# A change to a kernel

A Trainium2 kernel in raw Bass. Each change is traced through the code before it is run; then its result is given, and at the end why.

## The inputs

From the reference program:

~~~python
D_MODEL = 1024
BATCH = 1
SEQ = 512
DEPTH = 1
N_META = 16
SSM_WIDTH = 1024
SSM_GROUP = 16
SSM_GROUPS = SSM_WIDTH // SSM_GROUP
SSM_STATE = 64
DT_MIN = 1e-3
DT_MAX = 1e-1
HGRN_WIDTH = 1024
HGRN_HEAD_DIM = 128
HGRN_HEADS = HGRN_WIDTH // HGRN_HEAD_DIM
HGRN_CHUNK = 16
D_FF = 2816
CONV_WIDTH = 3
EPS = 1e-6
IN_COLS = SSM_WIDTH + 4 * HGRN_WIDTH + 2 * D_MODEL
GRID_W = 64
N_MEM = 256
HEAD_DIM = 64
NA_HEADS = 6
NA_WIDTH = NA_HEADS * HEAD_DIM
NA_WIN_ROWS = 8
NA_WIN_COLS = 16
RW_HEADS = 6
RW_WIDTH = RW_HEADS * HEAD_DIM
DECAY_LORA = 64
AAA_LORA = 64
GATE_LORA = 128
MEM_HEADS = 4
MEM_WIDTH = MEM_HEADS * HEAD_DIM
N_BRANCH = 3
N_EXPERTS = 16
EC_CAPACITY = 2
EXPERT_FF = 2 * D_MODEL
RMS_EPS = 1e-6
GN_EPS = 64e-5
IN_WIDTHS = (NA_WIDTH, NA_WIDTH, NA_WIDTH, RW_WIDTH, RW_WIDTH, RW_WIDTH, DECAY_LORA, AAA_LORA, GATE_LORA, MEM_WIDTH, D_MODEL, D_MODEL, D_MODEL)
D_IN = sum(IN_WIDTHS)
_drawn_inputs = setup_inputs
def setup_inputs(seed=0):
    out = dict(first_inputs(seed))
    for name, value in second_inputs(seed + 1).items():
        if name != "x":
            out[name + "_2"] = value
    return out
def setup_inputs(seed=0):
    import zlib
    import numpy as np
    out = dict(_drawn_inputs(seed))
    spreads = {}
    factors = {'ssm_lambda_re': 64.0,
     'ssm_b_re': 3.042,
     'ssm_b_im': 3.367,
     'ssm_c_re': 3.165,
     'ssm_c_im': 3.294,
     'hgrn_norm_g': 4.797,
     'ffn_norm_g': 2.764,
     'conv_b': 4.631,
     'norm_mix_g_2': 3.333,
     'norm_mem_g_2': 8.0,
     'na_rpb_2': 32.689,
     'rw_mu_w_2': 25.702,
     'rw_w2_2': 2.913,
     'rw_a0_2': 3.421,
     'rw_k_k_2': 55.52,
     'rw_k_a_2': 5.349,
     'rw_ln_g_2': 44.136,
     'rw_ln_b_2': 58.128,
     'norm_ffn_g_2': 11.905,
     'norm_final_g_2': 7.766}
    for name, (base, spread) in spreads.items():
        noise = np.random.default_rng([zlib.crc32(name.encode()), seed]).standard_normal(out[name].shape)
        drawn = base * np.exp(spread * noise) if base else spread * noise
        out[name] = jnp.asarray(drawn.astype(out[name].dtype))
    for name, factor in factors.items():
        out[name] = (out[name] * factor).astype(out[name].dtype)
    return out
~~~

## The kernel

This version passes the check below. Parts that the changes do not touch are left out, as marked.

~~~python
from contextlib import ExitStack
import itertools
import numpy as np
import concourse.bass as bass
from concourse import mybir
P = 128
ALU = mybir.AluOpType
ACT = mybir.ActivationFunctionType
F32 = mybir.dt.float32
X = mybir.AxisListType.X
D_MODEL = 1024
KT = D_MODEL // P
SEQ = 512
# ... lines 14 to 19 left out
def opener(nc, ctx, stage):
# ... lines 21 to 30 left out
    def sb(name, shape, dt=F32):
        return ctx.enter_context(nc.sbuf_tensor(f"{stage}_{name}", shape, dt))
    def ps(name, shape):
        return ctx.enter_context(nc.psum_tensor(f"{stage}_{name}", shape, F32))
    def sem(name):
        sems.append(nc.alloc_semaphore(f"{stage}_{name}", num=own[0] + len(sems)))
        return sems[-1]
# ... lines 38 to 40 left out
    nc.tensor.matmul(to, w_high, x_low, start=start, stop=False)
    nc.tensor.matmul(to, w_low, x_high, start=False, stop=False)
    return nc.tensor.matmul(to, w_high, x_high, start=False, stop=stop)
def project_chain(nc, stage, steps, out_dram, x_raw, x_high, x_low, gain, gain_dram, sq_sum, w_next, w_next_high, w_next_low,
# ... lines 45 to 51 left out
    slots = [(n, j) for n in range(len(steps)) for j in range(per_step)]
# ... lines 53 to 56 left out
    with ExitStack() as ctx:
        sb, ps, sem = opener(nc, ctx, stage)
# ... lines 59 to 102 left out
        with nc.Block() as block:
            @block.sync
            def _(sp):
                for g, (n, j) in enumerate(slots):
# ... lines 107 to 117 left out
                    if g == 2 * per_step:
                        sp.dma_start(gain[:], gain_dram).then_inc(gain_loaded, 16)
# ... lines 120 to 143 left out
            def _(act):
# ... lines 145 to 160 left out
                for g, (n, j) in enumerate(slots):
# ... lines 162 to 183 left out
                    if goes_to == "out":
# ... lines 185 to 189 left out
                        for k in range(nm * j, nm * j + nm):
                            nc.scalar.activation(x_high[:, k], res[:, k], ACT.Copy, scale=gain[:, k:k + 1]).then_inc(
# ... lines 192 to 201 left out
            def _(dve):
# ... lines 203 to 217 left out
                for g, (n, j) in enumerate(slots):
# ... lines 219 to 236 left out
                    elif epilogue == "gate_add":
                        nc.vector.tensor_tensor(flat(gate[:, s]), y_of(s), flat(gate[:, s]), ALU.mult).then_inc(gated, 1)
                        dve.wait_ge(gated, sum(steps[i][2] == "gate_add" for i, _ in slots[:g + 1]))
# ... lines 240 to 266 left out
def conv_gated_ffn(nc, stage, x_dram, x_high, x_low, sq_sum, w, w_high, w_low, w_up_dram, conv_w_dram, conv_b_dram, w_down_dram,
# ... lines 268 to 272 left out
    FT = w_up_dram.shape[0] // (2 * P)
# ... lines 274 to 276 left out
    items = FT + pieces
    with ExitStack() as ctx:
        sb, ps, sem = opener(nc, ctx, stage)
# ... lines 280 to 312 left out
        def loads_of(n):
            if n < FT:
                return 32 * (n // 2)
            return 32 * (FT // 2 - 1) + 16 * ((n - FT) // 2 + 1)
# ... lines 317 to 320 left out
        with nc.Block() as block:
# ... lines 322 to 381 left out
            def _(act):
                act.dma_start(conv_w[:], conv_w_dram).then_inc(conv_loaded, 16)
                act.dma_start(conv_b[:], conv_b_dram).then_inc(conv_loaded, 16)
                def split_w_high(n):
                    s = n % 2
                    if n >= 2:
                        act.wait_ge(w_loaded[s], loads_of(n))
# ... lines 389 to 503 left out
COLS = CHUNKS
def in_and_s5_weights(nc, stage, x_dram, gain_dram, w_dram, lam_dram, b_dram, c_dram, d_dram, eye_dram, ident_dram, ident,
# ... lines 506 to 508 left out
    with ExitStack() as ctx:
        sb, ps, sem = opener(nc, ctx, stage)
# ... lines 511 to 518 left out
        gain = sb("gain", [P, KT])
# ... lines 520 to 573 left out
        with nc.Block() as block:
            @block.sync
            def _(sp):
                sp.dma_start(gain[:], gain_dram).then_inc(gain_loaded, 16)
# ... lines 578 to 663 left out
            def _(act):
                def split_x_high(k):
                    act.wait_ge(x_loaded[k], 16)
                    nc.scalar.activation(x_high[:, k], x_raw[:, k], ACT.Copy, scale=gain[:, k:k + 1]).then_inc(
# ... lines 668 to 938 left out
def s5_tail(nc, stage, u_dram, ident, wbt, toep, ca, s_mag, table, out_dram):
    GROUPS = 8
    with ExitStack() as ctx:
        sb, ps, sem = opener(nc, ctx, stage)
        u = sb("u", [P, SSM_GROUPS, COLS])
        mags = sb("mags", [P, PAIRS, COLS])
        part = sb("part", [P, 2, 2, 4, COLS])
# ... lines 946 to 966 left out
        with nc.Block() as block:
# ... lines 968 to 1047 left out
            def _(dve):
# ... lines 1049 to 1054 left out
                for m in range(KT):
# ... lines 1056 to 1061 left out
                    for r in (RE, IM):
                        nc.vector.tensor_tensor(part[:, r], v, turns[r], ALU.mult).then_inc(part_ready, 1)
# ... lines 1064 to 1066 left out
                    nc.vector.tensor_tensor(turned_in[:, RE], part[:, RE, RE], part[:, IM, IM], ALU.add).then_inc(turned_ready, 1)
                    nc.vector.tensor_tensor(turned_in[:, IM], part[:, RE, IM], part[:, IM, RE], ALU.subtract).then_inc(
# ... lines 1069 to 1078 left out
                    for r in (RE, IM):
                        nc.vector.tensor_tensor(part[:, r], scanned[:], turns[r], ALU.mult).then_inc(back_ready, 1)
# ... lines 1081 to 1090 left out
def hgrn2(nc, stage, p_dram, lb_dram, gain_dram, ident_dram, mask_dram, out_dram, x_high, x_low, x_scale, w_dram, gates_dram):
# ... lines 1092 to 1096 left out
    RING = 3 * per_tile
# ... lines 1098 to 1101 left out
    with ExitStack() as ctx:
        sb, ps, sem = opener(nc, ctx, stage)
# ... lines 1104 to 1116 left out
        before = sb("before", [P, 2, HCHUNKS])
# ... lines 1118 to 1121 left out
        gain = sb("gain", [P, 1])
        ident = sb("ident", [P, P])
# ... lines 1124 to 1204 left out
        with nc.Block() as block:
# ... lines 1206 to 1364 left out
            def _(dve):
# ... lines 1366 to 1416 left out
                def chain(n):
# ... lines 1418 to 1425 left out
                    for j in range(per_tile):
# ... lines 1427 to 1429 left out
                        if c == 0:
                            nc.vector.tensor_copy(states[:, g % RING], kv).then_inc(state_ready, 1)
# ... lines 1432 to 1502 left out
            def _(pe):
                def turn(n):
# ... lines 1505 to 1511 left out
                    nc.tensor.transpose(bank[0:m, 0, P:2 * P], v[:, h, span(i)], ident[:]).then_inc(turn_made, 1)
# ... lines 1513 to 1556 left out
                def turn_back(n):
# ... lines 1558 to 1561 left out
                    nc.tensor.transpose(bank[:, 1, 0:m], o_scaled[0:m, n % 2], ident[0:m, 0:m]).then_inc(back_made, 1)
# ... lines 1563 to 1609 left out
RING = 4
AHEAD = 3
def attentions(nc, stage, na_dram, mem_q_dram, mem_kv_dram, bias_dram, ident_dram, y_rw, w_dram, x_high, x_low, w, w_high, w_low):
# ... lines 1613 to 1620 left out
    with ExitStack() as ctx:
        sb, ps, sem = opener(nc, ctx, stage)
# ... lines 1623 to 1628 left out
        ident = sb("ident", [P, P])
# ... lines 1630 to 1633 left out
        weights = sb("weights", [P, 2, 2, P])
# ... lines 1635 to 1671 left out
        with nc.Block() as block:
            @block.sync
            def _(sp):
                sp.dma_start(v["na"][:], na_dram[2 * NA_WIDTH:].rearrange("(c p) t -> p c t", p=P)).then_inc(v_loaded, 16)
                sp.dma_start(ident[:], ident_dram).then_inc(ident_loaded, 16)
# ... lines 1677 to 1688 left out
            def _(pe):
                def turn_values(j):
                    kind, t, part = v_tiles[j]
# ... lines 1692 to 1758 left out
            def _(dve):
# ... lines 1760 to 1764 left out
                def soften(n):
                    kind, c, t = pairs[n]
                    dve.wait_ge(scores_made, n + 1)
                    if n >= RING:
                        dve.wait_ge(p_turn_made, n - RING + 1)
                    raw = bank[:, 2 * (n % 2):2 * (n % 2) + 2, 0:KEYS]
                    if kind == "na":
                        if t == 0:
                            dve.wait_ge(bias_loaded[c], 16)
                        nc.vector.scalar_tensor_tensor(s[:, n % RING], raw, HEAD_DIM ** -0.5, bias[:, 2 * c:2 * c + 2, t],
                                                       ALU.mult, ALU.add).then_inc(scores_ready, 1)
                    else:
                        nc.vector.tensor_scalar(s[:, n % RING], raw, HEAD_DIM ** -0.5, None, ALU.mult).then_inc(scores_ready, 1)
                    dve.wait_ge(scores_ready, n + 1)
                    nc.vector.tensor_reduce(low[:, n], s[:, n % RING], X, ALU.max, negate=True).then_inc(low_ready, 1)
                def weigh(n):
# ... lines 1781 to 1787 left out
                    for e in range(2):
                        nc.vector.tensor_scalar(weights[:, n % 2, e], ident[:], inverse[:, n, e:e + 1], None, ALU.mult).then_inc(
# ... lines 1790 to 1828 left out
            def _(act):
                for dst, part in ((q["na"], 0), (k["na"], 1)):
                    act.dma_start(dst[:], na_dram[part * NA_WIDTH:(part + 1) * NA_WIDTH].rearrange(
# ... lines 1832 to 1836 left out
                for j, (kind, t, part) in enumerate(v_tiles):
                    act.wait_ge(v_turn_made, j + 1)
                    nc.scalar.copy(v_tok[:, j, 0:CT[kind] * P], bank[:, 6 + j % 2, 0:CT[kind] * P]).then_inc(v_turn_ready, 1)
                def exponentials(n):
                    act.wait_ge(low_ready, n + 1)
                    for e in range(2):
                        nc.scalar.activation(s[:, n % RING, e], s[:, n % RING, e], ACT.Exp, bias=low[:, n, e:e + 1],
# ... lines 1844 to 1901 left out
FRONT_TILES = (3 * NA_WIDTH + 3 * RW_WIDTH + 2 * P + MEM_WIDTH + 3 * D_MODEL) // P
# ... lines 1903 to 1906 left out
def front(nc, stage, h_dram, gains_dram, w_dram, par_dram, mu_l_dram, lora_dram, ident_dram, x_high, x_low, scale, ident, ar, bh,
          kh, v, bonus, ends, lat_g, x_dram, p_dram):
    K, T = D_MODEL, SEQ
    N = RW_X * T
    tiles = FRONT_UPTO
    with ExitStack() as ctx:
        sb, ps, sem = opener(nc, ctx, stage)
# ... lines 1914 to 2010 left out
        with nc.Block() as block:
            @block.sync
            def _(sp):
                sp.dma_start(gains[:], gains_dram).then_inc(gains_loaded, 16)
                for n in range(tiles):
# ... lines 2016 to 2019 left out
                    if n == 1:
                        for dst, src in ((par, par_dram), (mu_l, mu_l_dram), (lora, lora_dram)):
                            sp.dma_start(dst[:], src).then_inc(par_loaded, 16)
                        sp.dma_start(ident[:], ident_dram).then_inc(ident_loaded, 16)
# ... lines 2024 to 2205 left out
            def _(dve):
# ... lines 2207 to 2263 left out
                def mix(to, j, mu, d, parts, mixed):
                    dve.wait_ge(parts, RW_X * (d + 1))
# ... lines 2266 to 2391 left out
def rwkv7(nc, stage, ar, bh, kh, v, bonus, ends, lat_g, ident, par_dram, g2_dram, masks_dram, eyes_dram, x_high, x_low, scale,
# ... lines 2393 to 2399 left out
    with ExitStack() as ctx:
        sb, ps, sem = opener(nc, ctx, stage)
# ... lines 2402 to 2485 left out
        out_made = sem("out_made")
# ... lines 2487 to 2499 left out
        def place(s, d):
# ... lines 2501 to 2522 left out
        with nc.Block() as block:
# ... lines 2524 to 2539 left out
            def _(act):
# ... lines 2541 to 2556 left out
                def memory(i):
# ... lines 2558 to 2567 left out
                    if i == 12:
                        act.wait_ge(consts_ready, 6)
                        act.wait_ge(mem_sum_made, 1)
                        nc.scalar.activation(mem_scale[:], bank[:, 0, 0:TM], ACT.Ln, bias=eps[:, 1:2], scale=1.0 / D_MODEL).then_inc(
# ... lines 2572 to 2585 left out
                def parts(g):
# ... lines 2587 to 2608 left out
                for g in range(G):
# ... lines 2610 to 2612 left out
                    if g >= 1:
                        parts(g - 1)
# ... lines 2615 to 2634 left out
                parts(G - 1)
# ... lines 2636 to 2659 left out
            def _(pe):
# ... lines 2661 to 2684 left out
                def turn(g, x):
# ... lines 2686 to 2694 left out
                    for j, a in enumerate((bh[:, d, x, at], kh[:, d, x, at], v[:, d, x, at], ar[:, d, x, 0, at])):
                        last = nc.tensor.transpose(bank[:, TURN_BANK[x], j * P:(j + 1) * P], a, ident[:])
# ... lines 2697 to 2836 left out
                for s in range(1, RSTEPS):
                    for d in range(2):
                        chunk, j, at = place(s, d)
# ... lines 2840 to 2868 left out
            def _(dve):
# ... lines 2870 to 3002 left out
                def rest(s, d):
                    _, j, at = place(s, d)
# ... lines 3005 to 3036 left out
                for x in range(RW_X):
                    dve.wait_ge(var_rooted, x + 1)
                    nc.vector.tensor_tensor(y[:, x], y[:, x], sq[:, x], ALU.mult).then_inc(tail, 1)
                    dve.wait_ge(tail, count + 2 * x + 1)
                    nc.vector.scalar_tensor_tensor(y[:, x], y[:, x], par[:, LN_G, x:x + 1], bonus[:, x], ALU.mult,
                                                   ALU.add).then_inc(tail, 1)
                    dve.wait_ge(tail, count + 2 * x + 2)
                    dve.wait_ge(gate_made, x + 1)
# ... lines 3045 to 3051 stand in the diff
    first_k = [sum(BRANCH_K[:b]) for b in range(3)]
    tiles = 2 * KT
    with ExitStack() as ctx:
        sb, ps, sem = opener(nc, ctx, stage)
        m_high = sb("m_high", [P, KT, T], F32R)
# ... lines 3057 to 3062 left out
        gain = sb("gain", [P, KT])
# ... lines 3064 to 3078 left out
        acc_ready = sem("acc_ready")
        squared = sem("squared")
        sq_added = sem("sq_added")
        xg_ready = sem("xg_ready")
        one_ready = sem("one_ready")
        routed = sem("routed")
# ... lines 3085 to 3091 stand in the diff
            @block.sync
            def _(sp):
                for g in range(tiles):
                    if g >= 3:
                        sp.wait_ge(w_ready, g - 2)
                    if g >= 2:
# ... lines 3098 to 3103 left out
                    if g == 2:
                        sp.dma_start(gain[:], gain_dram).then_inc(small_loaded, 16)
                        sp.dma_start(router[:], router_dram).then_inc(small_loaded, 16)
                    if 0 <= g - KT + 2 < KT:
                        m = g - KT + 2
                        sp.dma_start(acc[:, m], xv[:, m]).then_inc(acc_loaded[m], 16)
# ... lines 3110 to 3118 stand in the diff
                    if g >= 1:
                        pe.wait_ge(w_ready, g)
                    if g >= 2:
                        pe.wait_ge(gated_ready, g - 1)
                    for k, b in enumerate(branch_of):
                        done = three_passes(nc, bank[:, 3 * (g % 2) + b], w_high[:, g % 2, k], w_low[:, g % 2, k], x_high[:, k],
# ... lines 3125 to 3138 left out
                def route(m):
                    pe.wait_ge(xg_ready, m + 1)
                    at = P // ROUTER_GROUPS * (m % ROUTER_GROUPS)
                    last = nc.tensor.matmul(bank[at:at + P // ROUTER_GROUPS, 6], router[:, m], xg[:, m], start=(m < ROUTER_GROUPS),
# ... lines 3143 to 3158 left out
            def _(act):
# ... lines 3160 to 3175 left out
                for g in range(KT, tiles):
# ... lines 3177 to 3182 left out
                    nc.scalar.activation(sq[:, m % 2], acc[:, m], ACT.Square).then_inc(squared, 1)
                    nc.scalar.activation(xg[:, m], acc[:, m], ACT.Copy, scale=gain[:, m:m + 1]).then_inc(xg_ready, 1)
                act.wait_ge(routed, KT)
                nc.scalar.copy(router_parts[:], bank[:, 6]).then_inc(parts_ready, 1)
            @block.vector
            def _(dve):
# ... lines 3189 to 3216 left out
                for g in range(KT, tiles):
# ... lines 3218 to 3230 left out
                    nc.vector.tensor_tensor(acc[:, m], bank[:, 3 * (g % 2)], acc[:, m], ALU.add).then_inc(acc_ready, 1)
                dve.wait_ge(squared, KT)
                dve.wait_ge(sq_added, KT - 1)
                nc.vector.tensor_tensor(sq_sum[:], sq_sum[:], sq[:, (KT - 1) % 2], ALU.add).then_inc(sq_added, 1)
                dve.wait_ge(sums_made, 1)
                nc.vector.tensor_copy(square_sums[:], bank[:, 7, 0:TT]).then_inc(parts_ready, 1)
# ... lines 3237 to 3243 stand in the diff
    HALF = 512
    FC = EXPERT_FF // HALF
    FT = HALF // P
    RING = 7
    BATCH = 4
    BATCHES = EXPERTS // BATCH
    CHUNKS_ALL = EXPERTS * FC
    WIDE = BATCH * CAPACITY
    GROUP = P // 4
    with ExitStack() as ctx:
        sb, ps, sem = opener(nc, ctx, stage)
        ring = ctx.enter_context(nc.sbuf_tensor(f"{stage}_ring", [P, RING, FT * D_MODEL], F32, align_bytes=1024))
        z_high = sb("z_high", [P, TT, D_MODEL], F32R)
# ... lines 3257 to 3263 stand in the diff
        token_scale = sb("token_scale", [P, TT])
        eps = sb("eps", [P, 1])
        logits = sb("logits", [P, TT, EXPERTS])
        high = sb("high", [P, TT])
        affinity = sb("affinity", [P, TT, EXPERTS])
# ... lines 3269 to 3274 stand in the diff
        xe = xg[:].rearrange("p k t -> p (k t)").rearrange("p (b k n) -> p b k n", b=2, k=KT)
        sq = ring[:, 0].rearrange("p (k t) -> p k t", k=KT)
        scale = ring[:, 1, 0:T]
        sums = ring[:, 2, 0:T]
        left, chosen, ones = sg[0:EXPERTS, 0], sg[0:EXPERTS, 1], router_parts[0:EXPERTS, :]
# ... lines 3280 to 3283 left out
        slot_loaded = [sem(f"slot_loaded{s}") for s in range(RING)]
# ... lines 3285 to 3303 left out
        out_made = sem("out_made")
# ... lines 3305 to 3316 left out
            return 0 if e == EXPERTS - 1 and q % 2 else 5
        parts = (gate_dram, up_dram, down_dram)
        items = []
        for n in range(CHUNKS_ALL + 1):
            if n < CHUNKS_ALL:
# ... lines 3322 to 3349 stand in the diff
                sp.wait_ge(stored, 16 * KT)
            @block.tensor
            def _(pe):
                for t in range(TT):
                    last = nc.tensor.matmul(bank[:, 0, t * EXPERTS:(t + 1) * EXPERTS], router_parts[:, t * P:(t + 1) * P], select[:],
                                            start=True, stop=True)
                last.then_inc(logits_made, 1)
                def turn_tokens(n):
# ... lines 3358 to 3360 left out
                    for j in range(4):
                        last = nc.tensor.transpose(bank[:, 2 + n % 4, j * P:(j + 1) * P],
                                                   xg[:, 4 * h + j, t * P:(t + 1) * P], ident[:])
# ... lines 3364 to 3367 left out
                for t in range(TT):
                    last = nc.tensor.transpose(bank[0:EXPERTS, 1, t * P:(t + 1) * P], affinity[:, t], ident[:])
# ... lines 3370 to 3373 left out
                for t in range(TT):
                    last = nc.tensor.transpose(bank[:, 0, t * EXPERTS:(t + 1) * EXPERTS], chosen[:, t * P:(t + 1) * P],
                                               ident[0:EXPERTS, 0:EXPERTS])
                last.then_inc(place_turned, 1)
                pe.wait_ge(z_tok_ready, 2 * TT)
                def gather(b, v):
                    to = 4 + v if b == 0 else 7
                    if b >= 1:
                        pe.wait_ge(scatter_ready, BATCH * (b - 1) + v + 1)
                    for j in range(2):
                        k = 2 * v + j
                        for t in range(TT):
                            if k == 0 and t % 2 == 0:
                                pe.wait_ge(hot_ready, 2 * b + t // 2 + 1)
                            for part in (z_low, z_high):
                                last = nc.tensor.matmul(bank[:, to, j * WIDE:(j + 1) * WIDE], part[:, t, k * P:(k + 1) * P],
                                                        hot_r[b % 2][:, t],
                                                        start=(t == 0 and part is z_low),
                                                        stop=(t == TT - 1 and part is z_high))
                    last.then_inc(xe_made, 1)
                def hidden(n, half):
                    e, s = n // FC, n % 2
                    if half == 0:
                        if n % (BATCH * FC) == 0:
                            pe.wait_ge(xe_ready, BATCH * (e // BATCH + 1))
# ... lines 3399 to 3412 stand in the diff
                def turn(n):
                    s = n % 2
                    pe.wait_ge(act_ready, n + 1)
                    if n >= 2:
                        pe.wait_ge(act_t_ready, n - 1)
                    for j in range(FT):
                        at = s * FT * CAPACITY + j * CAPACITY
                        last = nc.tensor.transpose(bank[:, 2, at:at + CAPACITY], sg[0:CAPACITY, s, j * P:(j + 1) * P],
                                                   ident[0:CAPACITY, 0:CAPACITY])
# ... lines 3422 to 3437 stand in the diff
                    pe.wait_ge(weighted, e + 1)
                    if e >= 1:
                        pe.wait_ge(xe_ready, min(BATCH * BATCHES, BATCH + e))
                        pe.wait_ge(scatter_ready, e)
                    for t in range(TT):
                        last = nc.tensor.transpose(bank[:, 7, t * P:(t + 1) * P],
                                                   hot_aff[:, e % 2, t].rearrange("p h s -> p (h s)"), ident[:])
                    last.then_inc(scatter_made, 1)
                def combine(e, q):
# ... lines 3447 to 3454 left out
                    for h in range(2):
                        last = nc.tensor.matmul(bank[:, part_bank(e, q) + h], ye[64 * h:64 * h + 64, e % 2, q * P:(q + 1) * P],
                                                scatter[64 * h:64 * h + 64, e % 2, :], start=True, stop=True)
                    last.then_inc(part_made, 1)
                for v in range(BATCH):
                    gather(0, v)
                pe.wait_ge(xe_ready, BATCH)
                for n in range(CHUNKS_ALL + 1):
                    e, c = n // FC, n % FC
                    if n < CHUNKS_ALL:
# ... lines 3465 to 3467 left out
                    if n < CHUNKS_ALL:
# ... lines 3469 to 3471 left out
                    if n < CHUNKS_ALL and c == 2:
                        turn_scatter(e)
                    if n < CHUNKS_ALL and c == 3 and e // BATCH + 1 < BATCHES:
                        gather(e // BATCH + 1, e % BATCH)
# ... lines 3476 to 3493 left out
            def _(act):
# ... lines 3495 to 3500 left out
                nc.scalar.activation(token_scale[:], square_sums[:], ACT.Ln, bias=eps[:, 0:1], scale=1.0 / D_MODEL).then_inc(scale_log, 1)
# ... lines 3502 to 3512 left out
                def take(b, v):
                    act.wait_ge(xe_made, BATCH * b + v + 1)
                    nc.scalar.copy(xe[:, b % 2, 2 * v:2 * v + 2], bank[:, 4 + v if b == 0 else 7].rearrange(
                        "p (k n) -> p k n", k=2)).then_inc(xe_ready, 1)
                def silu(n):
# ... lines 3518 to 3520 left out
                    nc.scalar.activation(sg[0:CAPACITY, n % 2], bank[0:CAPACITY, n % 2], ACT.Silu).then_inc(silu_ready, 1)
                def turned(n):
                    s = n % 2
                    act.wait_ge(act_turned, n + 1)
                    if n >= 2:
                        act.wait_ge(out_made, n - 1)
                    nc.scalar.copy(act_t[:, s].rearrange("p j n -> p (j n)"),
                                   bank[:, 2, s * FT * CAPACITY:(s + 1) * FT * CAPACITY]).then_inc(act_t_ready, 1)
                def turned_scatter(e):
# ... lines 3530 to 3532 left out
                    nc.scalar.copy(scatter[:, e % 2], bank[:, 7]).then_inc(scatter_ready, 1)
                for v in range(BATCH):
                    take(0, v)
                for n in range(CHUNKS_ALL + 1):
# ... lines 3537 to 3539 left out
                    if n < CHUNKS_ALL:
                        silu(n)
                    if n < CHUNKS_ALL and c == 2:
                        turned_scatter(e)
                    if n < CHUNKS_ALL and c == 3 and e // BATCH + 1 < BATCHES:
                        take(e // BATCH + 1, e % BATCH)
                act.wait_ge(out_made, CHUNKS_ALL)
                for j, m in enumerate(order_of):
                    act.wait_ge(part_added, 2 * FT * (EXPERTS - 1) + j + 1)
                    nc.scalar.activation(sq[:, m], acc[:, m], ACT.Square).then_inc(squared, 1)
# ... lines 3550 to 3552 left out
                nc.scalar.activation(scale, bank[:, 4], ACT.Ln, bias=eps[:, 0:1], scale=1.0 / D_MODEL).then_inc(final_log, 1)
# ... lines 3554 to 3567 left out
            def _(dve):
# ... lines 3569 to 3588 left out
                for r in range(CAPACITY // 8):
# ... lines 3590 to 3599 left out
                def one_hot(b):
                    if b >= 2:
                        dve.wait_ge(xe_made, BATCH * (b - 1))
                    grid = [P, 2, BATCH, CAPACITY]
                    for t in range(0, TT, 2):
                        nc.vector.tensor_tensor(hot_r[b % 2][:, t:t + 2].rearrange("p t (e s) -> p t e s", e=BATCH),
                                                slots[:].unsqueeze(1).unsqueeze(1).broadcast_to(grid),
                                                place_tok[:, t:t + 2, BATCH * b:BATCH * b + BATCH].unsqueeze(3).broadcast_to(grid),
                                                ALU.is_equal).then_inc(hot_ready, 1)
                def weigh(e):
                    b = e // BATCH
# ... lines 3611 to 3613 left out
                    grid = [P, TT, 2, CAPACITY]
                    nc.vector.tensor_tensor(hot_aff[:, e % 2], hot[b % 2][:, :, e % BATCH].unsqueeze(2).broadcast_to(grid),
                                            affinity[:, :, e].unsqueeze(2).unsqueeze(3).broadcast_to(grid),
                                            ALU.mult).then_inc(weighted, 1)
                def product(n):
                    s = n % 2
                    dve.wait_ge(silu_ready, n + 1)
                    nc.vector.tensor_tensor(sg[0:CAPACITY, s], sg[0:CAPACITY, s], bank[64:64 + CAPACITY, s],
                                            ALU.mult).then_inc(act_ready, 1)
                def add(e, q):
                    dve.wait_ge(part_made, FT * e + q + 1)
                    if e >= 1:
                        dve.wait_ge(part_added, 2 * (FT * (e - 1) + q + 1))
                    for h in range(2):
                        nc.vector.tensor_tensor(acc[:, FT * h + q], acc[:, FT * h + q], bank[:, part_bank(e, q) + h], ALU.add).then_inc(
                            part_added, 1)
                one_hot(0)
                for n in range(CHUNKS_ALL + 1):
# ... lines 3632 to 3640 stand in the diff
                    if c == 0 and e >= 1:
                        dve.wait_ge(out_made, FC * e)
                        if e >= 3:
                            dve.wait_ge(part_made, FT * (e - 2))
                        nc.vector.tensor_copy(ye[:, (e - 1) % 2], bank[:, 3 + (e - 1) % 2]).then_inc(y_ready, 1)
                    if n >= FC + 1:
# ... lines 3647 to 3650 left out
                for m in order_of:
                    nc.vector.scalar_tensor_tensor(acc[:, m], acc[:, m], gain[:, m:m + 1], scale, ALU.mult,
# ... lines 3653 to 3655 left out
MOE_PLACES = MOE_AFFINITY + 2 * (CAPACITY // 8) + 3
D_FF = 2816
def two_blocks(nc, d, out_dram):
# ... lines 3659 to 3661 left out
    p = scratch("p", 4 * D_MODEL, LEN)
    p_gates = scratch("p_gates", 2 * D_MODEL, KEPT)
    u = scratch("u", D_MODEL, LEN)
    ya_raw = scratch("ya_raw", D_MODEL, LEN)
    yb = scratch("yb", D_MODEL, LEN)
    h1 = scratch("h1", D_MODEL, KEPT)
    h2 = scratch("h2", D_MODEL, SEQ)
    with ExitStack() as keep:
# ... lines 3670 to 3673 left out
        ident = s5_only.enter_context(nc.sbuf_tensor("s5_ident", [P, P], F32))
# ... lines 3675 to 3679 left out
        in_and_s5_weights(nc, "in", d["h"], d["mix_norm_g"], d["w_in"], d["ssm_lam"], d["ssm_b"], d["ssm_c"], d["ssm_d"],
                          d["ssm_eye"], d["ident"], ident, wbt, toep, ca, s_mag, table, x_high, x_low, x_scale, p, u)
        s5_tail(nc, "s5", u, ident, wbt, toep, ca, s_mag, table, ya_raw)
        s5_only.close()
        hgrn2(nc, "hgrn", p, d["hgrn_lb"], d["hgrn_norm_g"], d["ident"], d["hgrn_mask"], yb, x_high, x_low, x_scale,
              d["w_in"][5 * D_MODEL:7 * D_MODEL], p_gates)
    with ExitStack() as keep:
# ... lines 3687 to 3689 left out
        gain = keep.enter_context(nc.sbuf_tensor("ffn_gain", [P, KT], F32))
        w = keep.enter_context(nc.sbuf_tensor("ffn_w", [P, 2, 2, KT, P], F32))
        place = -(-nc.sbuf_base // 32) * 32
        w_high = keep.enter_context(nc.sbuf_tensor("ffn_w_high", [P, 2, 2, KT, P], F32R))
        w_low = keep.enter_context(nc.sbuf_tensor("ffn_w_low", [P, 2, 2, KT, P], F32R))
        x_raw = nc.alloc_sbuf_tensor_at("merge_x_raw", [P, KT, KEPT], F32, offset=place)
# ... lines 3696 to 3698 left out
        project_chain(nc, "merge", [(ya_kept, d["ssm_w_glu"], "glu", ya_kept, "x"),
                                    (None, d["w_ssm_proj"], "gate", p_gates[0:D_MODEL], "merged"),
                                    (yb_kept, d["w_hgrn_proj"], "gate_add", p_gates[D_MODEL:2 * D_MODEL], "x"),
                                    (None, d["w_out"], "add", h_kept, "out")], h1, x_raw, x_high, x_low, gain, d["ffn_norm_g"], sq_sum,
                      w, w_high, w_low, first_weights)
        conv_gated_ffn(nc, "ffn", h1, x_high, x_low, sq_sum, w, w_high, w_low, d["w_up"], d["conv_w"], d["conv_b"], d["w_down"], h2)
    x = scratch("x", D_MODEL, SEQ)
    widths = [3 * NA_WIDTH, MEM_WIDTH, 3 * D_MODEL]
# ... lines 3707 to 3711 left out
    with late, ExitStack() as keep:
        bonus = keep.enter_context(nc.sbuf_tensor("rw_bonus", [P, RW_X, SEQ], F32))
        with ExitStack() as recurrent:
            def kept(name, *shape, dt=F32):
                return recurrent.enter_context(nc.sbuf_tensor(f"rw_{name}", [P, *shape], dt))
# ... lines 3717 to 3719 left out
            ident = kept("ident", P)
# ... lines 3721 to 3726 left out
            front(nc, "front", h2, d["gains_2"], d["w_in_2"], d["rw_par"], d["rw_mu_l"], d["rw_lora"], d["ident"], x_high, x_low, scale,
                  ident, ar, bh, kh, v, bonus, ends, lat_g, x, p2)
            rwkv7(nc, "rw", ar, bh, kh, v, bonus, ends, lat_g, ident, d["rw_par"], d["rw_g2_2"], d["rw_masks"], d["rw_eyes"], x_high,
# ... lines 3730 to 3735 left out
        attentions(nc, "att", p_na, q_mem, kv, d["na_bias"], d["ident"], bonus, d["w_merge_2"], x_high, x_low, w, w_high, w_low)
        def kept_late(name, shape):
            return late.enter_context(nc.sbuf_tensor(name, shape, F32, side="right"))
        acc = kept_late("acc", [P, KT, SEQ])
        xg = kept_late("xg", [P, KT, SEQ])
        router_parts = kept_late("router_parts", [P, SEQ])
        square_sums = kept_late("square_sums", [P, SEQ // P])
        select = kept_late("select", [P, EXPERTS])
        ident = kept_late("ident", [P, P])
# ... lines 3745 to 3758 stand in the diff
    return np.ascontiguousarray(a.reshape(-1, P).T)
def by_state(a):
    a = a.reshape(PAIRS, 2, SSM_STATE, *a.shape[2:])
    return np.moveaxis(a, 0, 2).reshape(P, PAIRS, *a.shape[3:])
def laid_out(v):
# ... lines 3764 to 3769 left out
    d["w_in"] = v["w_in"][0].reshape(KT, P, IN_TILES + GATE_TILES, P).transpose(2, 1, 0, 3).reshape(-1, D_MODEL)
    d["gains_2"] = np.stack([d.pop("final_norm_g"), d.pop("norm_mix_g_2")], 1)
    widths = (3 * NA_WIDTH, RW_WIDTH, RW_WIDTH, RW_WIDTH, P, P, MEM_WIDTH, 3 * D_MODEL)
# ... lines 3773 to 3776 left out
    d["w_in_2"] = w.reshape(KT, P, FRONT_TILES + MEM_TILES, P).transpose(2, 1, 0, 3).reshape(-1, D_MODEL)
# ... lines 3778 to 3784 left out
    d["w_merge_2"] = np.concatenate([a.reshape(KT, P, KT, P).transpose(2, 1, 0, 3).reshape(-1, D_MODEL)
                                     for a in (w, v["w_out_2"][0])], 0)
    d["router_2"] = np.zeros((P, KT, P // ROUTER_GROUPS), np.float32)
    d["router_2"][:, :, 0:EXPERTS] = v["w_router_2"][0].reshape(KT, P, EXPERTS).transpose(1, 0, 2)
    d["select"] = np.tile(np.eye(P // ROUTER_GROUPS, EXPERTS, dtype=np.float32), (ROUTER_GROUPS, 1))
    for name in ("w_exp_gate_2", "w_exp_up_2"):
        d[name] = v[name][0].reshape(EXPERTS, KT, P, 4, 512).transpose(0, 3, 2, 1, 4).reshape(-1, 4096)
    d["w_exp_down_2"] = v["w_exp_down_2"][0].reshape(EXPERTS, 4, 4, P, D_MODEL).transpose(0, 1, 3, 2, 4).reshape(-1, 4096)
# ... lines 3793 to 3815 left out
    d["ident"] = np.eye(P, dtype=f32)
    d["rw_eyes"] = np.concatenate([np.tile(np.eye(n, dtype=f32), (P // n, 1)) for n in (HEAD_DIM, RCHUNK)], 1)
    d["slots"] = np.broadcast_to(np.arange(1, CAPACITY + 1, dtype=f32), (P, CAPACITY))
# ... lines 3819 to 3825 left out
    return {name: np.ascontiguousarray(a) for name, a in d.items()}
def kernel(**inputs):
    import concourse.bacc as bacc
    from concourse.bass_utils import run_bass_kernel_spmd
    arrays = laid_out({name: np.asarray(a) for name, a in inputs.items()})
    nc = bacc.Bacc("TRN2", target_bir_lowering=False, num_devices=1)
    ins = {name: nc.dram_tensor(f"in_{name}", a.shape, mybir.dt.from_np(a.dtype), kind="ExternalInput").ap()
           for name, a in arrays.items()}
    out = nc.dram_tensor("out", (D_MODEL, SEQ), F32, kind="ExternalOutput").ap()
    two_blocks(nc, ins, out)
    r = run_bass_kernel_spmd(nc, [{f"in_{name}": a for name, a in arrays.items()}], core_ids=[0])
    return np.ascontiguousarray(r.results[0]["out"].T).reshape(1, SEQ, D_MODEL)
~~~

## The check

Each version is built for the chip and then run in the instruction-level simulator with its race detector on. The run must end, and the outputs must be finite and agree with the reference within bounds. A version can fail by a data race, a semaphore race, a deadlock, NaN or inf, wrong values, a read of memory that it has not written, or a refusal by the build. The simulator fills memory that was never written with NaN and refuses most reads of bytes that still belong to an earlier tile.

## Change 1, to the kernel above

~~~diff
--- before.py
+++ after.py
@@ -3045,7 +3045,7 @@
                     nc.vector.tensor_tensor(bonus[:, x], y[:, x], bank[:, GATE_BANK[x]], ALU.mult).then_inc(out_made, 1)
 ROUTER_GROUPS = 4
 def merge_and_router(nc, stage, x_high, x_low, w, w_high, w_low, gate_dram, x_dram, w_dram, gain_dram, router_dram, constants,
-                     acc, xg, router_parts, square_sums, first_gate, first_gate_dram):
+                     acc, xg, router_parts, square_sums, first_down, first_down_dram):
     T = SEQ
     TT = T // P
     branch_of = [b for b, kt in enumerate(BRANCH_K) for _ in range(kt)]
@@ -3085,7 +3085,7 @@
         sums_made = sem("sums_made")
         parts_ready = sem("parts_ready")
         constants_loaded = sem("constants_loaded")
-        first_gate_loaded = sem("first_gate_loaded")
+        first_down_loaded = sem("first_down_loaded")
         gv = gate_dram.rearrange("(b m p) t -> m p b t", b=3, p=P)
         xv = x_dram.rearrange("(m p) t -> p m t", p=P)
         with nc.Block() as block:
@@ -3110,9 +3110,9 @@
                     if g == KT:
                         for dst, src in constants:
                             sp.dma_start(dst, src).then_inc(constants_loaded, 16)
-                sp.dma_start(first_gate, first_gate_dram).then_inc(first_gate_loaded, 16)
+                sp.dma_start(first_down, first_down_dram).then_inc(first_down_loaded, 16)
                 sp.wait_ge(constants_loaded, 16 * len(constants))
-                sp.wait_ge(first_gate_loaded, 16)
+                sp.wait_ge(first_down_loaded, 16)
             @block.tensor
             def _(pe):
                 def branch_tile(g):
@@ -3237,7 +3237,7 @@
 EXPERTS = 16
 CAPACITY = 2 * SEQ // EXPERTS
 EXPERT_FF = 2 * D_MODEL
-def expert_ffn(nc, stage, acc, xg, router_parts, square_sums, select, ident, slots, gain, late_parts, first_gate, gate_dram, up_dram,
+def expert_ffn(nc, stage, acc, xg, router_parts, square_sums, select, ident, slots, gain, late_parts, first_down, gate_dram, up_dram,
                down_dram, out_dram):
     T = SEQ
     TT = T // P
@@ -3257,7 +3257,7 @@
         z_place = -(-nc.sbuf_base // 32) * 32
         z_low = sb("z_low", [P, TT, D_MODEL], F32R)
         z_raw = nc.alloc_sbuf_tensor_at(f"{stage}_z_raw", [P, TT, D_MODEL], F32, offset=z_place)
-        scatter, hot_aff, act_t, ye, hot_odd = late_parts
+        scatter, hot_aff, ye, hot_odd = late_parts
         hot_even = sb("hot_even", [P, TT, BATCH * CAPACITY], F32R)
         hot_r = [hot_even, hot_odd]
         hot = [part[:].bitcast(F32).rearrange("p t (e s) -> p t e s", e=BATCH) for part in hot_r]
@@ -3269,6 +3269,7 @@
         place_tok = sb("place_tok", [P, TT, EXPERTS])
         best = sb("best", [EXPERTS, 8])
         sg = sb("sg", [P, 2, HALF])
+        act_t = sb("act_t", [P, 2, FT, CAPACITY])
         all_ones = sb("all_ones", [P, P])
         group_rows = sb("group_rows", [P, P])
         bank = ps("bank", [P, 8, 512])
@@ -3322,28 +3323,24 @@
                 items += [(n, 0), (n, 1)]
             if n >= 1:
                 items += [(n - 1, 2)]
+        items.remove((0, 2))
         place = {item: i for i, item in enumerate(items)}
         def slot_of(n, part):
-            return (place[n, part] - 1) % RING
+            return place[n, part] % RING
         def loads_of(n, part):
-            return 16 * ((place[n, part] - 1) // RING + 1)
-        def weights_of(n, part):
-            return first_gate[:] if place[n, part] == 0 else ring[:, slot_of(n, part)]
+            return 16 * (place[n, part] // RING + 1)
         order_of = [m for q in range(FT) for m in (q, FT + q)]
         with nc.Block() as block:
             @block.sync
             def _(sp):
                 for i, (n, part) in enumerate(items):
-                    if i == 0:
-                        continue
-                    if i - RING >= 1:
+                    if i >= RING:
                         used, used_part = items[i - RING]
                         if used_part == 2:
                             sp.wait_ge(out_made, used + 1)
                         else:
                             sp.wait_ge(hidden_made, used + 1)
-                    slot = slot_of(n, part)
-                    sp.dma_start(ring[:, slot], parts[part][n * P:(n + 1) * P, :]).then_inc(slot_loaded[slot], 16)
+                    sp.dma_start(ring[:, i % RING], parts[part][n * P:(n + 1) * P, :]).then_inc(slot_loaded[i % RING], 16)
                 for j, m in enumerate(order_of):
                     sp.wait_ge(scaled, j + 1)
                     sp.dma_start(out_dram[m * P:(m + 1) * P, :], acc[:, m]).then_inc(stored, 16)
@@ -3399,14 +3396,13 @@
                         if n >= 2:
                             pe.wait_ge(act_ready, n - 1)
                         for g in range(2):
-                            if place[n, g] >= 1:
-                                pe.wait_ge(slot_loaded[slot_of(n, g)], loads_of(n, g))
+                            pe.wait_ge(slot_loaded[slot_of(n, g)], loads_of(n, g))
                     at = (e % BATCH) * CAPACITY
                     for k in range(4 * half, 4 * half + 4):
                         for g in range(2):
                             last = nc.tensor.matmul(bank[64 * g:64 * g + 64, s],
                                                     xe[:, (e // BATCH) % 2, k, at:at + CAPACITY],
-                                                    weights_of(n, g)[:, k * HALF:(k + 1) * HALF],
+                                                    ring[:, slot_of(n, g), k * HALF:(k + 1) * HALF],
                                                     start=(k == 0), stop=(k == KT - 1))
                     if half == 1:
                         last.then_inc(hidden_made, 1)
@@ -3422,16 +3418,17 @@
                     last.then_inc(act_turned, 1)
                 def output(n):
                     e, c, s = n // FC, n % FC, n % 2
-                    slot = slot_of(n, 2)
+                    weights = first_down[:] if n == 0 else ring[:, slot_of(n, 2)]
                     pe.wait_ge(act_t_ready, n + 1)
-                    pe.wait_ge(slot_loaded[slot], loads_of(n, 2))
+                    if n >= 1:
+                        pe.wait_ge(slot_loaded[slot_of(n, 2)], loads_of(n, 2))
                     if c == 0 and e >= 2:
                         pe.wait_ge(y_ready, e - 1)
                     for j in range(FT):
                         for h in range(2):
                             at = j * D_MODEL + h * HALF
                             last = nc.tensor.matmul(bank[64 * h:64 * h + 64, 3 + e % 2], act_t[:, s, j],
-                                                    ring[:, slot, at:at + HALF],
+                                                    weights[:, at:at + HALF],
                                                     start=(c == 0 and j == 0), stop=(c == FC - 1 and j == FT - 1))
                     last.then_inc(out_made, 1)
                 def turn_scatter(e):
@@ -3632,9 +3629,11 @@
                     e, c = n // FC, n % FC
                     if n < CHUNKS_ALL:
                         product(n)
-                    if n == 0:
+                    if n == 1:
+                        dve.wait_ge(out_made, 1)
                         weigh(0)
-                    if n < CHUNKS_ALL and c == 0 and e % BATCH == 0 and e // BATCH + 1 < BATCHES:
+                        one_hot(1)
+                    if 1 <= n < CHUNKS_ALL and c == 0 and e % BATCH == 0 and e // BATCH + 1 < BATCHES:
                         one_hot(e // BATCH + 1)
                     if c == 3 and e + 1 < EXPERTS:
                         weigh(e + 1)
@@ -3745,14 +3744,14 @@
         slots = kept_late("slots", [P, CAPACITY])
         gain = kept_late("final_gain", [P, KT])
         late_parts = [kept_late("scatter", [P, 2, SEQ]), kept_late("hot_aff", [P, 2, SEQ // P, 2, CAPACITY]),
-                      kept_late("act_t", [P, 2, 4, CAPACITY]), kept_late("ye", [P, 2, 512]),
+                      kept_late("ye", [P, 2, 512]),
                       late.enter_context(nc.sbuf_tensor("hot_odd", [P, SEQ // P, 4 * CAPACITY], mybir.dt.float32r, side="right"))]
-        first_gate = nc.alloc_sbuf_tensor_at("first_gate", [P, 4 * D_MODEL], F32, offset=nc.sbuf_top + 32 - nc.sbuf_top % 32)
+        first_down = nc.alloc_sbuf_tensor_at("first_down", [P, 4 * D_MODEL], F32, offset=nc.sbuf_top + 32 - nc.sbuf_top % 32)
         constants = ((select[:], d["select"]), (ident[:], d["ident"]), (slots[:], d["slots"]), (gain[:], d["norm_final_g_2"]))
         merge_and_router(nc, "merge_2", x_high, x_low, w, w_high, w_low, g_all, x, d["w_merge_2"], d["norm_ffn_g_2"],
-                         d["router_2"], constants, acc, xg, router_parts, square_sums, first_gate[:], d["w_exp_gate_2"][0:P, :])
+                         d["router_2"], constants, acc, xg, router_parts, square_sums, first_down[:], d["w_exp_down_2"][0:P, :])
         keep.close()
-        expert_ffn(nc, "moe", acc, xg, router_parts, square_sums, select, ident, slots, gain, late_parts, first_gate,
+        expert_ffn(nc, "moe", acc, xg, router_parts, square_sums, select, ident, slots, gain, late_parts, first_down,
                    d["w_exp_gate_2"], d["w_exp_up_2"],
                    d["w_exp_down_2"], out_dram)
 def by_partition(a):
~~~

### Trace

1. Hunks in order.
 - `merge_and_router`: `first_gate` becomes `first_down`, and the semaphore is renamed. The DMA at the end of the SP stream, 16 KiB per partition, stays.
 - `expert_ffn` signature: renamed argument.
 - `late_parts` loses `act_t`.
 - `act_t` becomes `sb("act_t", [P, 2, FT, CAPACITY])` after `sg`.
 - Item list: `(0, 2)` removed, slots are `place % RING`, and every item is loaded into the ring.
 - `hidden`: always waits on `slot_loaded` and reads the ring.
 - `output`: chunk 0 reads `first_down`, with no load wait.
 - DVE loop: `weigh(0)` and `one_hot(1)` move to n == 1, behind `out_made >= 1`.
 - `two_blocks`: the right-side `act_t` goes, and `first_down` is placed by the same formula from `nc.sbuf_top`.

2. Ring list. The visible rule gives 0:(0,0), 1:(0,1), 2:(1,0), 3:(1,1), 4:(2,0), 5:(2,1), 6:(1,2), 7:(3,0), 8:(3,1), 9:(2,2). Item 7 goes to slot 0, waits `hidden_made >= 1` for item (0,0), and its reader waits 16*(7//7+1) = 32. Item 13, (5,0), reuses slot 6 after `out_made >= 2`. The last item is number 190, (63,2), in slot 1, and its reader waits 16*(190//7+1) = 448. Slot 1 receives items 1, 8, ..., 190, which is 28 loads, or 448. Each reload waits for the last reader of the same slot, so two loads of one slot are never in flight together. The ring closes.

3. Does any lookup still ask for `place[0, 2]`? `output(0)` takes `first_down[:]` and skips the wait under `if n >= 1`. `hidden` asks only for parts 0 and 1. No KeyError.

4. Is `first_down` filled before `output(0)`? SP ends the merge block with `sp.wait_ge(first_down_loaded, 16)`, and `expert_ffn` runs in a later block. The source `d["w_exp_down_2"][0:P, :]` is 4096 columns of chunk 0, the same rows as `parts[2][0:P]`. Correct data.

5. `act_t` size: 2*4*64*4 = 2048 bytes. It leaves the right side and joins the left, so the peak in the expert stage is unchanged. ACT writes `act_t[:, s]` whole before `act_t_ready`, and PE reads after it. No unwritten bytes.

6. Which tensors share bytes with `first_down`? Right-side tensors in order of creation end with `slots`, `gain`, `scatter`, `hot_aff`, `ye`, `hot_odd`. Sizes per partition:
 - `scatter`: 2*512*4 = 4096
 - `hot_aff`: 2*4*2*64*4 = 4096
 - `ye`: 2*512*4 = 4096
 - `hot_odd`: 4*256*4 = 4096

 Total 16384. Before, `act_t` added 2048, making 18432. `first_down` itself is 4*1024*4 = 16384 bytes.

7. Late writers against the read in `output(0)`. `hot_aff` is first written by `weigh(0)` and `hot_odd` by `one_hot(1)`, both behind `dve.wait_ge(out_made, 1)`. `out_made` rises on the last matmul of `output(0)`, and matmuls complete in program order. `scatter` is written by `turned_scatter(0)` at n == 2, after PE's `pe.wait_ge(weighted, e + 1)`, hence after `weigh(0)`. `ye` is first written at n == 4 behind `out_made >= 4`. All four are ordered after the read.

8. Can the new DVE wait close a cycle? DVE does `product(0)`, `product(1)`, then waits `out_made >= 1`. `output(0)` needs `act_t_ready >= 1`, from `turned(0)` after `turn(0)`, which needs `act_ready >= 1` from `product(0)`. `turn_scatter(0)` is at c == 2 and `gather(1, 0)` at c == 3, so PE needs neither `weighted` nor `hot_ready >= 3` at n == 1. The exact call order inside the PE loop is left out, but no printed wait of `output(0)` leads back to `weigh(0)`. `one_hot(1)` still precedes `one_hot(2)` at n == 16, so `hot_ready` counts agree.

9. Placement to the byte. Let T be `nc.sbuf_top` after `hot_odd`, taken as the lowest address of the right side. The late parts fill [T, T+16384), and `final_gain`, 8*4 = 32 bytes, created just before `scatter`, fills [T+16384, T+16416). The start is `nc.sbuf_top + 32 - nc.sbuf_top % 32`. This adds 32 when T is a multiple of 32 and 32 - T%32 otherwise, never 0. If placements are aligned to 32, `first_down` is [T+32, T+16416) and covers all of `gain`. If they are packed, the 16-byte `square_sums` could leave T%32 at 16, and the range is [T+16, T+16400), covering `gain` columns 0 to 3. Before the change the same end fell inside `scatter`, since the parts reached T+18432, so the offset was harmless.

10. Could padding save it? All four late sizes and `gain` are multiples of 32, so 32-byte alignment leaves no gap between `scatter` and `gain`. Only a different meaning of `sbuf_top` (for instance the last free byte) would make the start exactly the start of `hot_odd`. The allocator is not printed, so this remains a doubt.

11. Who writes the shared bytes? At g == KT, SP issues `sp.dma_start(dst, src).then_inc(constants_loaded, 16)`, with `(gain[:], d["norm_final_g_2"])` last. After the loop comes `sp.dma_start(first_down, first_down_dram)`, and only then `sp.wait_ge(constants_loaded, 16 * len(constants))`. No printed wait on `constants_loaded` lies between the two DMAs. "DMA: Bandwidth & Descriptors" in the Trainium skill says that DMAs on one queue or engine are not ordered in completion, and that the completion semaphore is the ordering available. Unless some other wait covers the first, the two writes to the same bytes are therefore unordered. Even if the later one lands last, the final `scalar_tensor_tensor` reads `gain[:, m:m + 1]` as expert weights, giving wrong outputs.

12. Weighing. The ring, the renamed semaphores, the moved DVE work and the relocated `act_t` close. The overlay has lost its 2 KiB of slack, and the upward offset pushes its tail into `final_gain`. The first thing met is the write-write overlap of the two DMAs in the merge stage. Wrong values would come only after that. The remaining doubt is what `nc.sbuf_top` denotes. Forecast: a data race.

Verdict before the run: it fails with a data race (chance of passing: 33 in 100).

### Result

The version read memory that it had not written, or went out of bounds.

~~~text
RuntimeError: Attempt to read data for sbuf tensor final_gain (id: 184) accessed memory that's potentially conflicting with
  - first_down_22001 (line 3749, 
~~~

## Trying a fix

Steps 9 and 11 found this overlap. The message, cut after `line 3749`, refuses a read of `final_gain` because `first_down_22001` covers its bytes. The repair restores 32 bytes above `scatter`, which serves whichever residue `nc.sbuf_top` has.

~~~diff
--- before.py
+++ after.py
@@ -3744,4 +3744,5 @@
         slots = kept_late("slots", [P, CAPACITY])
         gain = kept_late("final_gain", [P, KT])
+        kept_late("overlay_slack", [P, 8])
         late_parts = [kept_late("scatter", [P, 2, SEQ]), kept_late("hot_aff", [P, 2, SEQ // P, 2, CAPACITY]),
                       kept_late("ye", [P, 2, 512]),
~~~

The new 32 bytes lie between `gain` and `scatter`, so the late parts and the slack reach T+16416. The formula starts `first_down` at most 32 bytes above T, and its 16384 bytes end there at the latest. The new cost is 32 bytes in the expert stage. The printed tensors sum to about 211700 of about 212800 bytes, before the 1024-byte alignment of `ring`, so it should fit. A fault hidden behind the early stop remains possible. Chance of passing: 85 in 100.

The patched version passed the check.

The pass confirms that the restored 32 bytes end the refused read; it does not settle the residue of `nc.sbuf_top`, and the patched version was not run on a chip. The patch cures the overlap and keeps the whole change. "The new cost is 32 bytes in the expert stage" is incomplete: the merge stage holds them too. The sum of about 211700 bytes guesses that left-out lines allocate nothing more.

## Why change 1 failed

Data live together need disjoint bytes; the rule comes from the code's arithmetic and the checker's refusal. Before the change, `act_t` stretched the late parts to T+18432, so `first_gate`, which ended at T+16416 at the latest, still stopped inside `scatter`, which is first written at n == 2, after the matmuls of chunk 0 have read `first_gate`. Without `act_t` the late parts end at T+16384, where `final_gain` begins, and `first_down` reaches past that end.

On a chip, the `gain` and `first_down` DMAs would write shared bytes. Both are read later, so whichever write lands last, the shared bytes of the other are lost: those of `gain` or those of the tail of the expert weights.

The trace in hindsight. Steps 9 to 11 found the overlap. Step 12 ranked its effect wrongly: "The first thing met is the write-write overlap of the two DMAs". The skill's rule about the chip was taken to be what the checker reports first. The given check also "refuses most reads of bytes that still belong to an earlier tile", and step 11 already had a read of `gain` after another tensor's write. Those two together pointed to a refused read. Why the race detector did not stop at the two DMAs is not shown; step 12 named only wrong values after the race and never weighed a refused read.

Step 9's packed case stays open: the patched version covers both residues, so its pass does not tell them apart. Step 10's doubt falls, since the message names `final_gain`. The recounted ring numbers of step 2 and the 16384 and 18432 totals hold.

To carry over. When a tensor is removed from a group that a fixed-offset tensor overlays, recompute both ends of the overlay. Where the alignment formula moves even an already aligned base, as here, either correct the formula or keep enough slack above the overlaid group for its largest shift, as the patch does.
